# A change to a kernel

A Trainium2 kernel in Tile. Each change is traced through the code before it is run; then its result is given, and at the end why.

## The inputs

From the reference program:

~~~python
D_MODEL = 1024
BATCH = 1
SEQ = 256
DEPTH = 1
ATT_HEAD_DIM = 128
ATT_HEADS = 8
ATT_WIDTH = ATT_HEADS * ATT_HEAD_DIM
MOBA_BLOCK = 256
MOBA_TOPK = 3
MOBA_QCHUNK = 64
REL_BUCKETS = 32
REL_MAX_DIST = 2048
MLSTM_HEADS = 4
MLSTM_WIDTH = D_MODEL
MLSTM_HEAD_DIM = MLSTM_WIDTH // MLSTM_HEADS
MLSTM_CHUNK = 64
QKV_BLOCK = 4
CONV_WIDTH = 4
MIX_WIDTH = ATT_WIDTH + MLSTM_WIDTH
IN_COLS = 4 * ATT_WIDTH + 2 * MLSTM_WIDTH
RMS_EPS = 1e-6
LN_EPS = 1e-5
kernel_name = "hymba_moba_mlstm_sandwich"
_first_inputs = setup_inputs
_narrow_inputs = setup_inputs
~~~

The reference program's inputs, by name, type and shape:

~~~text
x: float32 [1, 256, 1024]
rel_bias: float32 [32, 8]
g_pre: float32 [1, 1024]
g_post: float32 [1, 1024]
w_in: float32 [1, 1024, 6144]
conv_w: float32 [1, 4, 1024]
conv_b: float32 [1, 1024]
wq_m: float32 [1, 256, 4, 4]
wk_m: float32 [1, 256, 4, 4]
wv_m: float32 [1, 256, 4, 4]
w_if: float32 [1, 3072, 8]
b_if: float32 [1, 8]
mh_norm: float32 [1, 1024]
skip: float32 [1, 1024]
w_out: float32 [1, 2048, 1024]
~~~

## The kernel

This version passes the check below.

~~~python
import math
from contextlib import ExitStack
import numpy as np
import concourse.bass as bass
import concourse.tile as tile
from concourse import mybir
from concourse._compat import with_exitstack
F32 = mybir.dt.float32
F32R = mybir.dt.float32r
AF = mybir.ActivationFunctionType
OP = mybir.AluOpType
PSUM = bass.MemoryType.PSUM
DRAM = bass.MemoryType.DRAM
P = 128
D = 1024
S = 256
KT = D // P
AH = 8
MH = 4
EH = 256
NEG = -1.0e30
REL_BUCKETS = 32
REL_MAX_DIST = 2048
RMS_EPS = 1e-6
LN_EPS = 1e-5
WAKE = 11
VWAIT = 1
CONV = (1, 3, 4, 5)
GATES = 9
PBUF = 2
HEADS = 18
HSTEP = 2
ASTEP = 3
YOUNG = (28, 31)
TALL = 32 + MH
FIRST = ((23, 16, 22), (21, 17, 20), (12, 14, 18), (13, 15, 19),
         (8, 6, 10), (9, 7, 11), (2, 0, 4), (3, 1, 5))
def dram(ap, offset, dims):
    return bass.AP(tensor=ap.tensor, offset=ap.offset + offset, ap=[list(d) for d in dims])
@with_exitstack
def hybrid_layer(ctx, tc, x, xw, small, wide, bias_t, g_post, w_in, w_out, out):
    nc = tc.nc
    pe, act, dve, pool = nc.tensor, nc.scalar, nc.vector, nc.gpsimd
    cst = ctx.enter_context(tc.tile_pool(name="cst", bufs=1))
    def pad(n):
        cst.tile([P, n // 4], F32, name="pad%d" % n)
    wts = ctx.enter_context(tc.tile_pool(name="wts", bufs=3))
    wrk = ctx.enter_context(tc.tile_pool(name="wrk", bufs=2))
    psm = ctx.enter_context(tc.tile_pool(name="psm", bufs=8, space=PSUM))
    drm = ctx.enter_context(tc.tile_pool(name="drm", bufs=1, space=DRAM))
    ctx.enter_context(tc.manual_schedule())
    def bank(name):
        return psm.tile([P, 512], F32, tag="bank", name=name)
    def raw_tile(name):
        return wts.tile([P, 2048], F32, tag="raw", name=name)
    def half_kb(name, n):
        return wrk.tile([P, n], F32, tag="kb2", name=name, bufs=6)
    chunks = CHUNKS
    NIN = len(chunks)
    NALL = NIN + 8
    raws, his, los = {}, {}, {}
    def part_of(n, tag):
        o = 32 if n < NIN and chunks[n][:2] in (("v", 1), ("v", 2)) else 0
        return wts.tile([P, 2048 + 64], F32R, tag=tag, name="%s%d" % (tag, n))[:, o:o + 2048]
    def load_part(n, a, b):
        if n not in raws:
            raws[n] = raw_tile("raw%d" % n)
        src = dram(w_in, n * P * 2048 + a, [[2048, P], [1, b - a]]) if n < NIN else \
            dram(w_out, (n - NIN) * P * 2048 + a, [[2048, P], [1, b - a]])
        nc.sync.dma_start(raws[n][:, a:b], src)
    def load(n):
        if n < NALL:
            load_part(n, 0, 2048)
    def split_hi(n, i, parts=2):
        if n >= NALL:
            return
        if i == 0:
            his[n] = part_of(n, "hi")
        w = 2048 // parts
        sl = slice(i * w, (i + 1) * w)
        act.copy(his[n][:, sl], raws[n][:, sl])
    def split_lo(n, i, parts=2):
        if n >= NALL or n < 0:
            return
        if i == 0:
            los[n] = part_of(n, "lo")
        w = 2048 // parts
        sl = slice(i * w, (i + 1) * w)
        dve.tensor_tensor(los[n][:, sl], raws[n][:, sl], his[n][:, sl].bitcast(F32), OP.subtract)
    order = ORDER
    big = ctx.enter_context(tc.tile_pool(name="big", bufs=1))
    def big_pad(n, gaps=[]):
        gaps.append(n)
        big.tile([P, n // 4], F32, name="gap%d" % len(gaps))
    first = big.tile([P, 6144 + 8], F32, name="first")
    def third(i):
        return first[:, 2048 * i:2048 * (i + 1)].rearrange("p (k s) -> p k s", s=S)
    def block(part, k, n=1):
        o = 256 * FIRST[k][part]
        return first[:, o:o + 256 * n]
    def load_first(a, b):
        nc.sync.dma_start(first[:, a:b], dram(xw, a, [[6152, P], [1, b - a]]))
    sm = cst.tile([P, NSMALL], F32, name="sm")
    cols, wb, blk, sel, bif = (sm[:, o:o + n] for o, n in SMALL)
    wb = wb.rearrange("p (i t o) -> p i t o", i=3, o=4)
    for a, b in ((5632, 6152), (5120, 5632), (4096, 5120), (3072, 4096), (1536, 3072), (0, 1536)):
        load_first(a, b)
    load(2)
    nc.sync.dma_start(sm, small)
    ones = cst.tile([P, 256], F32, name="ones")
    pad(384)
    pad(32)
    dve.memset(ones, 1.0)
    hhi = cst.tile([P, KT, S], F32R, name="hhi")
    hlo = cst.tile([P, KT, S], F32R, name="hlo")
    ident = cst.tile([P, P], F32, name="ident")
    pool.affine_select(ident, ones[:, 0:P], pattern=[[1, P]], compare_op=OP.is_equal, fill=0.0,
                       base=0, channel_multiplier=-1)
    nhalf = cst.tile([P, 2], F32, name="nhalf")
    pool.memset(nhalf, -0.5)
    wake = wrk.tile([P, 2], F32, name="wake")
    act.activation(wake, ones[:, 0:2], AF.Silu)
    def stay_awake(n):
        wk = bank("wake")
        one = nc.const_aps.tensor(1.0, [P, P])
        for _ in range(n):
            pe.matmul(wk[:, 0:P], one, one, start=True, stop=True)
    stay_awake(WAKE)
    gcol = first[:, 6144:]
    xc = third(1)
    big_pad(96)
    sq = big.tile([P, 4, 2, S], F32, tag="ym0", name="sq")
    big_pad(192)
    part = big.tile([P, S], F32, tag="ym1v", name="part")
    def rms_squares(q):
        xq = first[:, 5120:6144].rearrange("p (i t s) -> p i t s", i=2, t=2)[:, :, 0, :] \
            if q == 0 else block(2, 2 * q, 2).rearrange("p (k s) -> p k s", s=S)
        act.activation(sq[:, q], xq, AF.Square)
    def rms_add(q):
        dve.tensor_tensor(sq[:, 0], sq[:, 0], sq[:, q], OP.add)
    def scale_and_split(q):
        if q == 0:
            for n in range(2):
                his[n] = part_of(n, "hi")
                los[n] = part_of(n, "lo")
        def scale(k):
            act.activation(hhi[:, k, :], block(2, k), AF.Copy, scale=gcol[:, k:k + 1])
            dve.scalar_tensor_tensor(hlo[:, k, :], block(2, k), gcol[:, k:k + 1],
                                     hhi[:, k, :].bitcast(F32), op0=OP.mult, op1=OP.subtract)
        def split(n, k, blocks):
            sl, w = slice(256 * k, 256 * (k + blocks)), block(n, k, blocks)
            act.copy(his[n][:, sl], w)
            dve.tensor_tensor(los[n][:, sl], w, his[n][:, sl].bitcast(F32), OP.subtract)
        k = 2 * q
        if q == 0:
            for i in range(2):
                scale(i)
                split(0, i, 1)
        else:
            scale(k)
            scale(k + 1)
            split(0, k, 2)
        split(1, k, 2)
    rcol = cst.tile([P, 2], F32, name="rcol")
    rbc = cst.tile([P, S], F32, name="rbc")
    def rms_sums():
        ss = bank("ss")
        for t in range(2):
            pe.matmul(ss[:, 2 * t:2 * t + 2], part[:, t * P:(t + 1) * P], ones[:, 0:2],
                      start=True, stop=True)
        return ss
    def rms_root(ss):
        dve.tensor_scalar(rcol, ss[:, 0:4].rearrange("p (t i) -> p t i", i=2)[:, :, 0], 1.0 / D,
                          RMS_EPS, op0=OP.mult, op1=OP.add)
        pool.tensor_tensor(rcol, rcol, nhalf, OP.pow)
    def rms_diag():
        dg = half_kb("dg", S)
        for t in range(2):
            dve.tensor_scalar(dg[:, t * P:(t + 1) * P], ident, rcol[:, t:t + 1], None, op0=OP.mult)
        return dg
    def rms_spread(dg):
        rp = bank("rp")
        pe.matmul(rp[:, 0:S], ones[:, 0:P], dg, start=True, stop=True)
        dve.tensor_copy(rbc, rp[:, 0:S])
    wgt = cst.tile([P, 16, 32], F32, name="wgt")
    bd = big.tile([P, 16, P], F32R, tag="ym0", name="bd").bitcast(F32)
    bda, bdv = bd[:, 0:8, :], bd[:, 8:16, :]
    bias = None
    big_pad(224)
    xma = big.tile([P, 6, S + 3], F32, tag="xm", name="xma")
    big_pad(192)
    xms = xma, big.tile([P, 2, S + 3], F32, tag="xmv", name="xmb")
    def xm(f, n=1):
        t, f = (xms[0], f) if f < 6 else (xms[1], f - 6)
        return t[:, f, :] if n == 1 else t[:, f:f + n, :]
    big_pad(32)
    v1h = big.tile([P, 2, MH, EH + 2], F32R, tag="v1", name="v1h")
    v1l = big.tile([P, 2, MH, EH + 2], F32R, name="v1l")
    big_pad(32)
    tmp = big.tile([P, 1288], F32, tag="ym1", name="tmp")
    tmpv = big.tile([P, 576], F32, tag="ym1v", name="tmpv")
    big_pad(64)
    wkr = tmp[:, 0:128]
    wifr = tmp[:, 128:896].rearrange("p (i n) -> p i n", i=3)
    nc.sync.dma_start(tmp[:, 0:896], wide)
    load(3)
    load(4)
    def setup_early():
        for t in xms:
            pool.memset(t[:, :, 0:3], 0.0)
        for v, one in ((v1h, 1.0), (v1l, 0.0)):
            v = v.bitcast(F32)
            pool.memset(v[:, :, :, EH:EH + 1], one)
            pool.memset(v[:, :, :, EH + 1:], 0.0)
        pool.memset(wgt, 0.0)
    def setup():
        qk = half_kb("qk", 128).rearrange("p (t j o) -> p t j o", j=4, o=4)
        dve.tensor_tensor(qk, wb[:, 0].unsqueeze(2).to_broadcast([P, 8, 4, 4]),
                          wkr.rearrange("p (t j o) -> p t j o", j=4, o=4), OP.mult)
        aqk = cst.tile([P, 8, 4], F32, name="aqk")
        dve.tensor_reduce(aqk, qk, axis=mybir.AxisListType.X, op=OP.add)
        dve.tensor_scalar(aqk, aqk, EH ** -0.5, None, op0=OP.mult)
        for t in range(8):
            for dst, src in ((bda, aqk), (bdv, wb[:, 2])):
                pool.tensor_tensor(dst[:, t, :].rearrange("p (m j) -> p m j", j=4),
                                   src[:, t, :].unsqueeze(1).to_broadcast([P, 32, 4]),
                                   blk.unsqueeze(2).to_broadcast([P, 32, 4]), OP.mult)
        yield 1
        weff = tmpv[:, 384:576].rearrange("p (i t g) -> p i t g", i=3, g=8)
        for i in range(3):
            wf = half_kb("wf", 256).rearrange("p (t g o) -> p t g o", g=8, o=4)
            dve.tensor_tensor(wf, wb[:, i].unsqueeze(2).to_broadcast([P, 8, 8, 4]),
                              wifr[:, i].rearrange("p (t o g) -> p t g o", g=8, o=4), OP.mult)
            dve.tensor_reduce(weff[:, i], wf, axis=mybir.AxisListType.X, op=OP.add)
            yield 1
        dve.tensor_tensor(wgt[:, 0:8, 0:8], weff[:, 0], weff[:, 1], OP.add)
        dve.tensor_copy(wgt[:, 8:16, 0:8], weff[:, 2])
    side = []
    def spawn(gen, at):
        side.append([at, gen])
    def run_side(slot):
        for item in side[::-1 if slot in YOUNG or slot >= 2 * NIN else 1]:
            if item[0] <= slot:
                wait = next(item[1], None)
                if wait is None:
                    side.remove(item)
                else:
                    item[0] = slot + wait
    ymh = yml = None
    dl = cst.tile([P, MH, 384], F32, name="dl")
    gc = cst.tile([P, 4, MH], F32, name="gc")
    qp = u = None
    def conv(c, ps):
        dve.tensor_tensor(xm(2 * c, 2)[:, :, 3:], ps, rb2, OP.mult)
        yield CONV[c]
        cv = half_kb("cv", 512).rearrange("p (i n) -> p i n", n=S)
        for i in range(2):
            f = 2 * c + i
            act.activation(cv[:, i], xm(f)[:, 0:S], AF.Copy, scale=cols[:, 8 + f:9 + f])
        yield 1
        for i in range(2):
            f = 2 * c + i
            for j in range(1, 4):
                dve.scalar_tensor_tensor(cv[:, i], xm(f)[:, j:j + S],
                                         cols[:, 8 + 8 * j + f:9 + 8 * j + f], cv[:, i],
                                         op0=OP.mult, op1=OP.add)
            yield 1
            act.activation(xc[:, f, :], cv[:, i], AF.Silu, bias=cols[:, 40 + f:41 + f])
        yield VWAIT
        vps = bank("vps").rearrange("p (t n) -> p t n", n=EH)
        places = [(t, i) for t in range(2) for i in range(2)]
        for t, i in places[::-1] if c == 1 else places:
            f = 2 * c + i
            pe.matmul(vps[:, t, i * P:(i + 1) * P], xm(f)[:, 3 + t * P:3 + (t + 1) * P],
                      bdv[:, f, :], start=True, stop=True)
        act.copy(v1h[:, :, c, 0:EH], vps)
        yield 1
        dve.tensor_tensor(v1l[:, :, c, 0:EH], vps, v1h[:, :, c, 0:EH].bitcast(F32), OP.subtract)
        qps = bank("qps").rearrange("p (a n) -> p a n", n=S)
        for i in range(2):
            pe.matmul(qps[:, i, :], bda[:, 2 * c + i, :], xc[:, 2 * c + i, :], start=True, stop=True)
        act.copy(qp[:, 2 * c:2 * c + 2, :], qps)
    pad(512)
    def row(name):
        return cst.tile([MH, S], F32, name=name)
    def gates():
        gp = bank("gp")
        for n in range(16):
            g = n % 4
            rhs = xc[:, n, :] if n < 8 else xm(n - 8)[:, 3:]
            pe.matmul(gp[32 * g:32 * g + 32, 0:S], wgt[:, n, :], rhs, start=n < 4, stop=n >= 12,
                      tile_position=(0, 32 * g))
        gsb = half_kb("gsb", S)
        act.copy(gsb, gp[:, 0:S])
        yield 1
        gif = bank("gif")
        pe.matmul(gif[0:TALL, 0:S], sel, gsb, start=True, stop=True)
        fb, lf, fc, ar = [row(n) for n in ("fb", "lf", "fc", "ar")]
        mx, gd = lf, fb
        dve.tensor_scalar(fb, gif[32:TALL, 0:S], bif[32:TALL, 1:2], None, op0=OP.add)
        dve.scalar_tensor_tensor(lf, fb, -1.0, fb, op0=OP.mult, op1=OP.min)
        yield 1
        act.activation(lf, lf, AF.Exp)
        act.activation(lf, lf, AF.Ln, bias=1.0)
        yield 1
        dve.scalar_tensor_tensor(lf, fb, 0.0, lf, op0=OP.min, op1=OP.subtract)
        dve.tensor_tensor_scan(fc, ones[0:MH, :], lf, 0.0, OP.mult, OP.add)
        dve.scalar_tensor_tensor(ar, gif[0:MH, 0:S], bif[0:MH, 0:1], fc, op0=OP.add, op1=OP.subtract)
        dve.tensor_tensor_scan(mx, ones[0:MH, :], ar, 0.0, OP.mult, OP.max)
        dve.tensor_tensor(fb, fc, mx, OP.add)
        dve.tensor_scalar(mx, mx, -1.0, None, op0=OP.mult)
        yield 1
        act.activation(gd, fb, AF.Exp, scale=-1.0)
        mdr = drm.tile([MH, S], F32, name="mdr")
        nc.gpsimd.dma_start(mdr, mx)
        nc.gpsimd.dma_start(dl[:, :, 0:S], dram(mdr, 0, [[0, P], [S, MH], [1, S]]))
        nc.gpsimd.dma_start(dl[:, :, S:], dram(mdr, P, [[0, P], [S, MH], [1, P]]))
        for o in (0, S):
            pool.affine_select(dl[:, :, o:o + P], dl[:, :, o:o + P], pattern=[[0, MH], [1, P]],
                               compare_op=OP.is_ge, fill=NEG, base=0, channel_multiplier=-1)
        yield 1
        cp = bank("cp")
        for i, (src, t) in enumerate(((ar, 0), (ar, 1), (gd, 0), (gd, 1))):
            pe.transpose(cp[:, 4 * i:4 * i + 4], src[:, t * P:(t + 1) * P], ident[0:MH, 0:MH])
        dve.tensor_copy(gc, cp[:, 0:16].rearrange("p (a h) -> p a h", h=MH))
    def mlstm_head(h):
        act.activation(dl[:, h, 0:S], dl[:, h, 0:S], AF.Exp, bias=gc[:, 0, h:h + 1])
        act.activation(dl[:, h, S:], dl[:, h, S:], AF.Exp, bias=gc[:, 1, h:h + 1])
        yield 1
        sp = bank("sp")
        for i in range(2):
            f = 2 * h + i
            pe.matmul(sp[:, 0:S], xc[:, f, 0:P], qp[:, f, :], start=i == 0, stop=i == 1)
        for i in range(2):
            f = 2 * h + i
            pe.matmul(sp[:, S:384], xc[:, f, P:], qp[:, f, P:], start=i == 0, stop=i == 1)
        g = half_kb("gmat", 384)
        dve.tensor_tensor(g, sp[:, 0:384], dl[:, h, :], OP.mult)
        yield 1
        gh = wrk.tile([P, 2, 384], F32R, name="gsplit", bufs=PBUF)
        act.copy(gh[:, 0], g)
        yield 1
        dve.tensor_tensor(gh[:, 1], g, gh[:, 0].bitcast(F32), OP.subtract)
        yield 1
        st = wrk.tile([P, 2, 6], F32, name="st")
        mv = wrk.tile([P, 2, 2], F32, name="mv")
        den = wrk.tile([P, 2], F32, name="den")
        nps = []
        for t in range(2):
            n = bank("nps")
            for i, (a, b) in enumerate(((0, v1h), (1, v1h), (0, v1l))):
                for s in range(t + 1):
                    o = S if s else t * P
                    pe.matmul(n[:, 0:EH + 2], gh[:, a, o:o + P], b[:, s, h, :],
                              start=i == 0 and s == 0, stop=i == 2 and s == t)
            nps.append(n)
        for t in range(2):
            dve.bn_stats(st[:, t, :], nps[t][:, 0:EH])
            dve.tensor_copy(den[:, t:t + 1], nps[t][:, EH:EH + 1])
            dve.bn_aggr(mv[:, t, :], st[:, t, :])
        al = wrk.tile([P, 2], F32, name="al")
        dve.scalar_tensor_tensor(al, den, -1.0, gc[:, 2:4, h], op0=OP.mult, op1=OP.max)
        dve.tensor_tensor(al, al, den, OP.max)
        dve.scalar_tensor_tensor(al, al, LN_EPS, al, op0=OP.mult, op1=OP.mult)
        dve.tensor_tensor(al, al, mv[:, :, 1], OP.add)
        pool.tensor_tensor(al, al, nhalf, OP.pow)
        be = wrk.tile([P, 2], F32, name="be")
        dve.scalar_tensor_tensor(be, mv[:, :, 0], -1.0, al, op0=OP.mult, op1=OP.mult)
        yield 1
        hn = wrk.tile([P, 2, EH], F32, name="hn", bufs=1)
        for t in range(2):
            act.activation(hn[:, t, :], nps[t][:, 0:EH], AF.Identity, bias=be[:, t:t + 1],
                           scale=al[:, t:t + 1])
        for e in range(2):
            f = 2 * h + e
            pool.tensor_scalar(u[:, f, :], xc[:, f, :], cols[:, 56 + f:57 + f], None, op0=OP.mult)
        yield 1
        ht = bank("ht").rearrange("p (e n) -> p e n", n=S)
        for e in range(2):
            for t in range(2):
                pe.transpose(ht[:, e, t * P:(t + 1) * P], hn[:, t, e * P:(e + 1) * P], ident)
        for e in range(2):
            f = 2 * h + e
            dve.scalar_tensor_tensor(u[:, f, :], ht[:, e, :], cols[:, 48 + f:49 + f], u[:, f, :],
                                     op0=OP.mult, op1=OP.add)
    gs, yah = {}, {}
    yal = cst.tile([P, 8, S], F32R, name="yal")
    pad(64)
    ym = {}
    gq = {}
    rb2 = rbc.unsqueeze(1).to_broadcast([P, 2, S])
    def attend(h):
        g, v0 = gq[h // 2]
        qt, kt, v1 = g[0], g[1], g[2]
        i = h % 2
        sp = bank("as")
        pe.matmul(sp[:, 0:S], qt[:, i, P:], kt[:, i, :], start=True, stop=True)
        pe.matmul(sp[:, S:384], qt[:, i, 0:P], kt[:, i, 0:P], start=True, stop=True)
        e = half_kb("ae", 384)
        mn = wrk.tile([P, 2], F32, name="amn")
        rs = wrk.tile([P, 2], F32, name="ars")
        parts = ((0, 0, S), (1, S, 384))
        for a, o, z in parts:
            dve.tensor_tensor_reduce(e[:, o:z], sp[:, o:z], bias[:, h, S - (z - o):], -1.0, 3.0e38,
                                     OP.add, OP.min, mn[:, a:a + 1])
        yield 1
        for a, o, z in parts:
            act.activation(e[:, o:z], e[:, o:z], AF.Exp, scale=-1.0, bias=mn[:, a:a + 1],
                           accum_out=rs[:, a:a + 1])
        yield 1
        dve.reciprocal(rs, rs)
        for a, o, z in parts:
            dve.tensor_scalar(e[:, o:z], e[:, o:z], rs[:, a:a + 1], None, op0=OP.mult)
        yield 1
        tp = bank("atp")
        for n, o in enumerate((S, 0, P)):
            pe.transpose(tp[:, n * P:(n + 1) * P], e[:, o:o + P], ident)
        pt = wrk.tile([P, 2, S], F32R, tag="gsplit", name="apt", bufs=PBUF)
        p1 = half_kb("ap1", P)
        act.copy(pt[:, 0], tp[:, 0:S])
        act.copy(p1, tp[:, S:384])
        yield 1
        dve.tensor_tensor(pt[:, 1], tp[:, 0:S], pt[:, 0].bitcast(F32), OP.subtract)
        yield 1
        op = bank("ao")
        vs = slice(i * P, (i + 1) * P)
        for n, (a, b) in enumerate(((0, 0), (1, 0), (0, 1))):
            pe.matmul(op[:, 0:S], v0[:, a, vs], pt[:, b], start=n == 0, stop=False)
        pe.matmul(op[:, P:S], v1[:, vs], p1, start=False, stop=True)
        y = half_kb("ay", S)
        dve.tensor_tensor(y, op[:, 0:S], gs[h], OP.mult)
        yield 1
        yah[h] = big.tile([P, S], F32R, tag="ya%d" % h, name="yah")
        act.copy(yah[h], y)
        yield 1
        dve.tensor_tensor(yal[:, h, :], y, yah[h].bitcast(F32), OP.subtract)
    def gate_a(c, ps):
        g = half_kb("g", 512).rearrange("p (a n) -> p a n", n=S)
        dve.tensor_tensor(g, ps, rb2, OP.mult)
        yield 1
        for i in range(2):
            h = 2 * c + i
            gs[h] = big.tile([P, S], F32, tag="ya%d" % h, name="gs")
            act.activation(gs[h], g[:, i], AF.Silu)
    def gate_z(c, ps):
        if c == 0:
            ym["h"] = big.tile([P, 8, S], F32R, tag="v1", name="ymh")
            ym["l"] = big.tile([P, 8, S], F32R, tag="ym0", name="yml")
        z = half_kb("zs", 512).rearrange("p (a n) -> p a n", n=S)
        dve.tensor_tensor(z, ps, rb2, OP.mult)
        yield 1
        act.activation(z, z, AF.Silu)
        f = slice(2 * c, 2 * c + 2)
        yield 1
        dve.tensor_tensor(z, z, u[:, f, :], OP.mult)
        yield 1
        act.copy(ym["h"][:, f, :], z)
        yield 1
        dve.tensor_tensor(ym["l"][:, f, :], z, ym["h"][:, f, :].bitcast(F32), OP.subtract)
    def evacuate(n, ps, slot):
        kind, c, _ = chunks[n]
        if kind == "m":
            spawn(conv(c, ps), slot)
            if c == 3:
                spawn(gates(), slot + GATES)
                for h in range(MH):
                    spawn(mlstm_head(h), slot + HEADS + HSTEP * h)
        elif kind == "z":
            spawn(gate_z(c, ps), slot)
        else:
            if kind == "g":
                spawn(gate_a(c, ps), slot)
            elif kind == "q":
                tag = ("ym1", "xm")[c % 2]
                g = big.tile([P, 5 * S + 8], F32, tag=tag, name="qkv")
                gq[c] = ([g[:, o:o + 2 * S].rearrange("p (i s) -> p i s", s=S) for o in (0, 2 * S)] +
                         [g[:, 4 * S + 8:]], big.tile([P, 2, S], F32R, tag=tag + "v", name="v0"))
                dve.scalar_tensor_tensor(gq[c][0][0], ps, P ** -0.5, rb2, op0=OP.mult, op1=OP.mult)
            elif kind == "k":
                dve.tensor_tensor(gq[c][0][1], ps, rb2, OP.mult)
            else:
                g, v = gq[c]
                act.activation(v[:, 0], ps[:, 0], AF.Copy, scale=rcol[:, 0:1])
                act.activation(g[2], ps[:, 1], AF.Copy, scale=rcol[:, 1:2])
                dve.scalar_tensor_tensor(v[:, 1], ps[:, 0], rcol[:, 0:1], v[:, 0].bitcast(F32),
                                         op0=OP.mult, op1=OP.subtract)
                spawn(attend(2 * c), slot + 1)
                spawn(attend(2 * c + 1), slot + ASTEP)
    def project(ps, n, m, ks, first, last):
        hi = his[n].rearrange("p (k c) -> p k c", c=256)
        lo = los[n].rearrange("p (k c) -> p k c", c=256)
        pairs = ((hi, hhi), (hi, hlo), (lo, hhi))
        for j in ks:
            wt, ht = pairs[j]
            for k in range(KT):
                a, b = wt[:, k, m * P:(m + 1) * P], ht[:, k, :]
                if chunks[n][0] == "v":
                    a, b = ht[:, k, m * P:(m + 1) * P], wt[:, k, :]
                pe.matmul(ps[:, m, :], a, b, start=first and j == ks[0] and k == 0,
                          stop=last and j == ks[-1] and k == KT - 1)
    def project_group(ps, n, q):
        hi = his[n].rearrange("p (k c) -> p k c", c=256)
        lo = los[n].rearrange("p (k c) -> p k c", c=256)
        pairs = ((hi, hhi), (hi, hlo), (lo, hhi))
        todo = [(j, k) for j in range(3) for k in (2 * q, 2 * q + 1)]
        if n == q == 0:
            todo.sort(key=lambda t: t[1])
        for j, k in todo:
            wt, ht = pairs[j]
            for i in range(2):
                pe.matmul(ps[:, i, :], wt[:, k, i * P:(i + 1) * P], ht[:, k, :],
                          start=k == 0 and i == 0 and j == 0,
                          stop=k == 7 and i == 1 and j == 2, skip_group_check=True)
    def split_next(n, m):
        split_hi(n + 2, m)
        if m == 0:
            split_lo(n + 1, 1)
        else:
            split_lo(n + 2, 0)
        if m == 0:
            load(n + 4)
    setup_early()
    def proj_bank():
        return bank("proj").rearrange("p (m n) -> p m n", n=S)
    done = [(n, proj_bank()) for n in range(2)]
    for q in range(4):
        scale_and_split(q)
        for n, ps in done:
            project_group(ps, n, q)
    for i in range(2):
        split_hi(2, i)
        split_lo(2, i)
    for q in range(4):
        rms_squares(q)
        if q:
            rms_add(q)
    dve.tensor_tensor(part, sq[:, 0, 0], sq[:, 0, 1], OP.add)
    slot = 4
    spawn(setup(), slot + 2)
    for n in range(2, NIN):
        ps = proj_bank()
        for m in range(2):
            if n == 2 and m == 0:
                project(ps, n, m, (0, 1, 2), True, True)
                split_hi(3, 0)
                split_hi(3, 1)
                split_lo(3, 0)
                load(5)
            elif n == 2:
                project(ps, n, m, (0,), True, False)
                rms_root(rms_sums())
                dg = rms_diag()
                project(ps, n, m, (1, 2), False, True)
                split_lo(3, 1)
                split_hi(4, 0)
                split_hi(4, 1)
                split_lo(4, 0)
                load(6)
            elif n == 3 and m == 0:
                project(ps, n, m, (0,), True, False)
                rms_spread(dg)
                qp = u = third(0)
                for _ in range(2):
                    evacuate(*done.pop(0), slot)
                run_side(slot)
                project(ps, n, m, (1, 2), False, True)
                split_next(n, m)
            else:
                while done:
                    evacuate(*done.pop(0), slot)
                run_side(slot)
                project(ps, n, m, (0, 1, 2), True, True)
                split_next(n, m)
            slot += 1
        done.append((n, ps))
        if n == 2:
            bias = third(2)
            nc.sync.dma_start(bias, bias_t.rearrange("p (h k) -> p h k", k=S))
    pieces = ((0, 0, 512), (0, 512, 512), (1, 0, 512), (1, 512, 256), (1, 768, 256))
    acc = []
    def multiply_out(j, p):
        n = NIN + j
        t, c, w = pieces[p]
        for i in range(2):
            f = (order[j] + i) % 8
            yh, yl = (yah[f], yal[:, f]) if order[j] < 8 else (ym["h"][:, f], ym["l"][:, f])
            for q, (yt, wt) in enumerate(((yh, his[n]), (yl, his[n]), (yh, los[n]))):
                for o in range(0, w, S):
                    pe.matmul(acc[p][:, o:o + S], yt[:, t * P:(t + 1) * P],
                              wt[:, i * D + c + o:i * D + c + o + S],
                              start=j == 0 and i == 0 and q == 0 and o == 0,
                              stop=j == 7 and i == 1 and q == 2 and o + S == w,
                              skip_group_check=True)
    steps = [(((j,), (0, 1)), ((j,), (2, 3, 4))) for j in range(6)]
    steps += [(((6,), (0, 1)), ((7,), (0, 1))), (((6, 7), (2,)), ((6, 7), (3, 4)))]
    xr = go = None
    def finish(p, first, last):
        t, c, w = pieces[p]
        a = acc[p][:, 0:w]
        sq = half_kb("sq", 512)
        act.activation(sq[:, 0:w], a, AF.Square, accum_out=ss[t][:, p:p + 1])
        if last:
            act.activation(rt[t], ss[t][:, p:p + 1], AF.Sqrt, bias=ms[t], scale=1.0 / D)
        else:
            dve.tensor_scalar(ms[t], ss[t][:, p:p + 1], 1.0 / D, RMS_EPS if first else ms[t],
                              op0=OP.mult, op1=OP.add)
        dve.tensor_tensor(ob[:, t, c:c + w], a, go[:, c:c + w], OP.mult)
        if last:
            dve.reciprocal(ms[t], rt[t])
    def store(t, c, w, queue):
        o = ob[:, t, c:c + w]
        dve.scalar_tensor_tensor(o, o, ms[t], xr[:, t, c:c + w], op0=OP.mult, op1=OP.add)
        queue.dma_start(dram(out, t * P * D + c, [[D, P], [1, w]]), o)
    ss = [wrk.tile([P, 8], F32, name="oss") for _ in range(2)]
    ms = [wrk.tile([P, 1], F32, name="oms") for _ in range(2)]
    rt = [s[:, 7:8] for s in ss]
    for j in range(8):
        for m in range(2):
            while done:
                evacuate(*done.pop(0), slot)
            run_side(slot)
            if not acc:
                acc = [bank("acc%d" % p) for p in range(5)]
            js, ps = steps[j][m]
            for p in ps:
                for jj in js:
                    multiply_out(jj, p)
                if j == 7 and m == 0:
                    finish(0, True, False)
                    finish(1, False, True)
                    store(0, 0, 512, nc.sync)
                    store(0, 512, 512, nc.sync)
                elif j == 7:
                    finish(p - 1, p == 3, False)
            split_next(NIN + j, m)
            slot += 1
        if j == 3:
            xr = first[:, 2048:4096].rearrange("p (t d) -> p t d", d=D)
            nc.sync.dma_start(xr, dram(x, 0, [[D, P], [P * D, 2], [1, D]]))
            go = big.tile([P, D], F32, tag="ym1", name="go")
            nc.sync.dma_start(go[:, 0:D], dram(g_post, 0, [[0, P], [1, D]]))
            ob = first[:, 0:2048].rearrange("p (t d) -> p t d", d=D)
    assert not side
    finish(4, False, True)
    store(1, 0, 384, nc.sync)
    store(1, 384, 384, nc.scalar)
    store(1, 768, 256, nc.sync)
CHUNKS = [("m", c, 4 * D + 256 * c) for c in range(4)]
CHUNKS += [("g", c, 3 * D + 256 * c) for c in range(4)]
for _pr in range(4):
    if _pr == 3:
        CHUNKS += [("z", c, 5 * D + 256 * c) for c in range(4)]
    CHUNKS += [(kind, _pr, base + 256 * _pr) for kind, base in (("q", 0), ("k", D), ("v", 2 * D))]
ORDER = [8, 10, 12, 14, 0, 2, 4, 6]
SMALL = ((0, 64), (64, 96), (160, 32), (192, 36), (228, 2))
NSMALL = 232
_OUT = ((1, S, D), "float32")
def _distance_buckets():
    half = REL_BUCKETS // 2
    to = np.full(384, -1)
    for n in range(256):
        b = n
        if n >= half:
            b = half + int(math.log(n / half) / math.log(REL_MAX_DIST / half) * (REL_BUCKETS - half))
        to[n] = min(b, REL_BUCKETS - 1)
    return to[P + np.arange(P)[:, None] - np.arange(S)[None, :]]
def _layouts(x, rel_bias, g_pre, g_post, w_in, conv_w, conv_b, wq_m, wk_m, wv_m, w_if, b_if,
             mh_norm, skip, w_out):
    f32 = np.float32
    out = {"x": np.ascontiguousarray(x)}
    w = w_in.reshape(4, 2, P, 6 * D).transpose(2, 0, 1, 3)
    parts = [w[:, :, :, c:c + 256].reshape(P, 8, 256) for _, _, c in CHUNKS[0:2]]
    parts.append(x.reshape(S, 8, P).transpose(2, 1, 0))
    xw = np.empty((P, 6152), f32)
    for k, places in enumerate(FIRST):
        for part, i in zip(parts, places):
            xw[:, 256 * i:256 * (i + 1)] = part[:, k]
    xw[:, 6144:] = g_pre.reshape(8, P).T
    out["xw"] = xw
    small = np.zeros((P, NSMALL), f32)
    small[:, 8:40] = conv_w.reshape(32, P).T
    small[:, 40:48] = conv_b.reshape(8, P).T
    small[:, 48:56] = mh_norm.reshape(8, P).T
    small[:, 56:64] = skip.reshape(8, P).T
    for i, w in enumerate((wq_m, wk_m, wv_m)):
        small[:, 64 + 32 * i:96 + 32 * i] = w.reshape(8, P, 4).transpose(1, 0, 2).reshape(P, 32)
    small[:, 160:192] = np.arange(P)[:, None] // 4 == np.arange(32)[None, :]
    for i in range(2):
        small[:, 192 + 32 * i:196 + 32 * i] = \
            np.arange(P)[:, None] % 32 == 4 * i + np.arange(4)[None, :]
        small[32 * i:32 * i + MH, 228 + i] = b_if.reshape(2, MH)[i]
    out["small"] = small
    wide = np.empty((P, 896), f32)
    of = np.arange(P) // 4
    wide[:, 0:128] = wk_m.reshape(8, 32, 16).transpose(1, 0, 2).reshape(32, 128)[of]
    wide[:, 128:] = w_if.reshape(24, 32, 32).transpose(1, 0, 2).reshape(32, 768)[of]
    out["wide"] = wide
    rows = np.concatenate([rel_bias, np.full((1, AH), NEG, f32)])
    out["bias"] = rows[_distance_buckets()].transpose(0, 2, 1).reshape(P, AH * S).astype(f32)
    out["g_post"] = np.ascontiguousarray(g_post)
    w = w_in.reshape(KT, P, 6 * D)
    out["w_in"] = np.stack([w[:, :, c:c + 256].transpose(1, 0, 2).reshape(P, 2048)
                            for _, _, c in CHUNKS])
    w = w_out.reshape(16, P, D)
    out["w_out"] = np.stack([w[j:j + 2].transpose(1, 0, 2).reshape(P, 2048) for j in ORDER])
    return out
def kernel(**inputs):
    import concourse.bacc as _bacc
    import concourse.tile as _tile
    from concourse.bass_utils import run_bass_kernel_spmd as _run
    nc = _bacc.Bacc("TRN2", target_bir_lowering=False, num_devices=1)
    arrays, args = {}, []
    for name, a in _layouts(**{k: np.asarray(v) for k, v in inputs.items()}).items():
        a = np.ascontiguousarray(a)
        arrays["in_%s_dram" % name] = a
        args.append(nc.dram_tensor("in_%s_dram" % name, a.shape, mybir.dt.from_np(a.dtype),
                                   kind="ExternalInput").ap())
    args.append(nc.dram_tensor("out_0_dram", _OUT[0], F32, kind="ExternalOutput").ap())
    with _tile.TileContext(nc) as tc:
        hybrid_layer(tc, *args)
    r = _run(nc, [arrays], core_ids=[0])
    return r.results[0]["out_0_dram"]
~~~

## The check

Each version is built for the chip and then run in the instruction-level simulator with its race detector on. The run must end, and the outputs must be finite and agree with the reference within bounds. A version can fail by a data race, a semaphore race, a deadlock, NaN or inf, wrong values, a read of memory that it has not written, or a refusal by the build. The simulator fills memory that was never written with NaN and refuses most reads of bytes that still belong to an earlier tile. Tile gives a tile its slot at its first write; tiles of one tag take their slots in the order in which the code first writes them, while other ready work may be reordered; a deadlock over slots is found when the kernel is built. The race detector takes semaphore waits and drains, with what follows from them, as order. Queue order serves between TensorE's matmuls and transposes, except in the row-tile case below; on another engine it does not order a compute instruction's write after an earlier compute instruction's read, whatever the distance. It also counts as data races, when nothing orders them, two engines on one PSUM bank and 32-partition quadrant, reads included; two matmuls from different row tiles of one tiling mode into one bank and quadrant; and two Pool instructions in which different Q7 cores both read or both write the same 16 partitions, the cores being counted from each operand's start partition. A wait on an engine's compute instruction covers its earlier compute instructions. Most reads of SBUF or PSUM bytes last written under another tensor's name are refused, padding included.

## Change 1, to the kernel above

~~~diff
--- before.py
+++ after.py
@@ -31,6 +31,7 @@
 HEADS = 18
 HSTEP = 2
 ASTEP = 3
+TWINS = (2, 3)
 YOUNG = (28, 31)
 TALL = 32 + MH
 FIRST = ((23, 16, 22), (21, 17, 20), (12, 14, 18), (13, 15, 19),
@@ -103,7 +104,8 @@
     sm = cst.tile([P, NSMALL], F32, name="sm")
     cols, wb, blk, sel, bif = (sm[:, o:o + n] for o, n in SMALL)
     wb = wb.rearrange("p (i t o) -> p i t o", i=3, o=4)
-    for a, b in ((5632, 6152), (5120, 5632), (4096, 5120), (3072, 4096), (1536, 3072), (0, 1536)):
+    for a, b in ((5632, 6152), (5120, 5632), (4096, 5120), (3072, 4096), (2048, 3072),
+                 (1536, 2048), (0, 1536)):
         load_first(a, b)
     load(2)
     nc.sync.dma_start(sm, small)
@@ -424,9 +426,14 @@
         yield 1
         op = bank("ao")
         vs = slice(i * P, (i + 1) * P)
+        twin = i == 1 and h // 2 in TWINS
+        if twin:
+            pe.matmul(op[:, P:S], v1[:, vs], p1, start=True, stop=False, skip_group_check=True)
         for n, (a, b) in enumerate(((0, 0), (1, 0), (0, 1))):
-            pe.matmul(op[:, 0:S], v0[:, a, vs], pt[:, b], start=n == 0, stop=False)
-        pe.matmul(op[:, P:S], v1[:, vs], p1, start=False, stop=True)
+            pe.matmul(op[:, 0:S], v0[:, a, vs], pt[:, b], start=n == 0 and not twin,
+                      stop=n == 2 and twin, skip_group_check=True)
+        if not twin:
+            pe.matmul(op[:, P:S], v1[:, vs], p1, start=False, stop=True, skip_group_check=True)
         y = half_kb("ay", S)
         dve.tensor_tensor(y, op[:, 0:S], gs[h], OP.mult)
         yield 1
@@ -485,7 +492,7 @@
                 dve.scalar_tensor_tensor(v[:, 1], ps[:, 0], rcol[:, 0:1], v[:, 0].bitcast(F32),
                                          op0=OP.mult, op1=OP.subtract)
                 spawn(attend(2 * c), slot + 1)
-                spawn(attend(2 * c + 1), slot + ASTEP)
+                spawn(attend(2 * c + 1), slot + (1 if c in TWINS else ASTEP))
     def project(ps, n, m, ks, first, last):
         hi = his[n].rearrange("p (k c) -> p k c", c=256)
         lo = los[n].rearrange("p (k c) -> p k c", c=256)
~~~

### Trace

1. The diff, hunk by hunk.
 - `TWINS = (2, 3)` is a new host tuple.
 - The `load_first` list cuts (1536, 3072) into (2048, 3072) and (1536, 2048): one more DMA on `nc.sync` into tile `first`.
 - In `attend`, for odd heads of pairs 2 and 3, the `p1` matmul into `op[:, P:S]` goes first with start=True. The three `v0` matmuls follow with start=False, and the last of them has stop=True. All get `skip_group_check=True`. Bank `ao` is touched.
 - `spawn(attend(2 * c + 1), ...)` uses slot + 1 for c in 2, 3 instead of slot + 3. This touches tags `kb2` (6), `gsplit` (2), `amn`/`ars` (2) and `bank` (8).

2. The load split. The list covers 5632-6152, 5120-5632, 4096-5120, 3072-4096, 2048-3072, 1536-2048 and 0-1536, with no hole or overlap. Does any reader straddle the new edge at 2048? For q=2, `FIRST` gives blocks 8,9 (2048-2560), 6,7 (1536-2048) and 10,11 (2560-3072). For q=3 it gives 2,3, 0,1 and 4,5, all below 1536. No block read straddles the edge. Source and destination offsets are both a, so the bytes match `xw`.

3. Could the extra DMA upset semaphores? The code writes no semaphores itself; Tile makes them. Nine sync DMAs now precede `wide` instead of eight, and the passing code already queued `wide`, `load(3)` and `load(4)` behind its eight. Each reader waits on the DMA whose bytes it reads, and the pieces are disjoint. No fault appears.

4. Accumulation for a twin head. `pe.matmul(op[:, P:S], v1[:, vs], p1, start=True ...)` has M=128 and N=128. The Trainium skill's PSUM page says a first matmul clears the bits of the whole 2 KiB bank over the quadrants it writes, here all four. Columns 128-255 are then set; 0-127 are clear.
 The n=0 matmul over `op[:, 0:S]` has start=False. It overwrites 0-127, whatever stale data lies there, and adds to 128-255, since the rule works by element. n=1 and n=2 add everywhere. The sum equals the old one up to rounding order.
 `project_group` already uses one start per bank with an untouched half. Its writes are uniform per matmul, while here one matmul meets both bit states; the elementwise rule covers that.

5. Non-twin heads: `start=n == 0 and not twin` is True at n=0, `stop=n == 2 and twin` is False, and the tail matmul keeps start=False, stop=True. These are the same flags as before, with the check skipped.
 Operands: `p1` is written by `act.copy` two stages earlier and `v1` by the activation in `evacuate`, so the moved read has its writer before it. The dtype pairs (F32 with F32, F32R with F32R) are unchanged. All these matmuls have K=128, so no second row tile enters the bank.

6. Slots. From chunk 3 on, chunk n evacuates at slot 2n+2. `v` of pair 2 is chunk 16, at slot 34; heads 4 and 5 both run 35 to 42. `v` of pair 3 is chunk 23, at slot 48; heads 6 and 7 both run 49 to 56. Stages: score s, exp s+1, normalise s+2, transpose s+3, low split s+4, output s+5, `yah` s+6, `yal` s+7.

7. `gsplit`, 2 slots: can two `apt` tiles at slot 38 wait on something later? Head 3 of the mLSTM starts at 32, writes `gh` at 34 and reads it last at 36. `apt` of head 3 is written at 34 and last read at 36. Both slots are free by 38; heads 4 and 5 take them and read last at 40. Heads 6 and 7 write at 52 and finish at 54. The demand is exactly two and is met.

8. `kb2`, 6 slots, in first-write order with lives: `gmat` 33-35, `ap1`3 34-36, `ay`2 34-36, `ae`4 35-38, `ae`5 35-38, `ay`3 36-38, `zs`0 36-40, `ap1`4 38-40, `ap1`5 38-40, `zs`1 38-42, `ay`4 40-42, `ay`5 40-42, `zs`2 40-44, `zs`3 42-46.
 Test each against the sixth before it:
 - `ae`4 and `ae`5 need `gmat`2 and `ae`3, done by 34.
 - `ay`3 needs `ap1`2 (34).
 - `zs`0 needs `gmat`3 (35).
 - `ap1`4 and `ap1`5 need `ap1`3 and `ay`2 (36).
 - `zs`1 needs `ae`4, whose transposes come earlier in slot 38, because the list runs forward and the gate was appended later.
 - `ay`4 needs `ae`5 (38), and `ay`5 needs `ay`3 (38).
 - `zs`2 needs `zs`0, whose last subtract runs in slot 40 ahead of it.
 - `zs`3 needs `ap1`4 (40).
 Every release precedes its claim in code order, so no cycle forms. From 49 on only two heads use the tag until `finish`, at slot 62.

9. `amn` and `ars`, 2 slots each: heads 4 and 5 write `mn` at 35 and read it at 36; `rs` is written at 36 and last read at 37. Head 3's were done by 33. Each pair fits exactly.

10. Banks up to 42: `atp`3, `op`2, `ps`17, `as`4, `as`5, two `nps`, `op`3, `ps`18, `ht`, `atp`4, `atp`5, `ps`19, `op`4, `op`5, `ps`20. The eighth before `atp`4 is `ps`17 (read at 36), before `atp`5 `as`4 (35), before `ps`19 `as`5 (35), and before `op`4 an `nps` (37). All are freed earlier.

11. Banks from 48 on: five `acc` banks stay to the end, leaving three. `as`7 and `as`6 at 49 are read in that stage, before `acc` 2-4 are first written. At 52 both `atp` tiles live until 53, so 5+2=7. At 54 two `op` banks again make 7. Reversed order at slots from 48 only swaps the two heads. Eight suffice.

12. Tile reuse by pair: tag `ym1` of pair 2 is last read at 40 and `go` claims it after slot 55; pair 3's `xm` is read to 54 with no later claimant. `gs` is read at s+5 and `yah` claims its slot at s+6, per head. `yah[7]` exists from 55, and order 6 is multiplied from slot 61. `bias` in `first` is read at 49; `xr` and `ob` use other thirds.

13. Weighing: the tightest new uses are the two `gsplit` slots at 38 and `zs`1 behind `ae`4, closed by the forward list order. The riskiest new access is the n=0 `v0` matmul across mixed written bits, closed by the start=True on `op[:, P:S]`, which clears the whole bank first. No fault was found; the forecast is a pass.

Verdict before the run: it passes the check (chance of passing: 90 in 100).

### Result

The version passed the check. It also gave the right result on a Trainium2 chip.

## Why change 1 passed

A near version deadlocked:

~~~text
DeadlockException: Deadlock detected!
Tile apt_1538 (needed by I-1540, InstTensorCopy from kernel.py::420) is waiting for a slot of tag 'gsplit' of pool 'wrk' (bufs=2); all of that tag's slots are held by apt_1530, gsplit_1522.
Tile raw21_1695 (needed by I-1696, InstDMACopy from kernel.py::70) is waiting for a slot of tag 'raw' of pool 'wts' (bufs=3); all of that tag's slots are held by raw18_1311, raw19_1437, raw20_1569.
If the tiles on a line above must be live at the same time, raise bufs= for their tag or give some of them another tag.
  line 719, in kernel: with _tile.TileContext(nc) as tc:
~~~

From that version to this one:

~~~diff
--- before.py
+++ after.py
@@ -31,5 +31,6 @@
 HEADS = 18
 HSTEP = 2
-ASTEP = 1
+ASTEP = 3
+TWINS = (2, 3)
 YOUNG = (28, 31)
 TALL = 32 + MH
@@ -104,5 +105,6 @@
     cols, wb, blk, sel, bif = (sm[:, o:o + n] for o, n in SMALL)
     wb = wb.rearrange("p (i t o) -> p i t o", i=3, o=4)
-    for a, b in ((5632, 6152), (5120, 5632), (4096, 5120), (3072, 4096), (1536, 3072), (0, 1536)):
+    for a, b in ((5632, 6152), (5120, 5632), (4096, 5120), (3072, 4096), (2048, 3072),
+                 (1536, 2048), (0, 1536)):
         load_first(a, b)
     load(2)
@@ -425,7 +427,12 @@
         op = bank("ao")
         vs = slice(i * P, (i + 1) * P)
+        twin = i == 1 and h // 2 in TWINS
+        if twin:
+            pe.matmul(op[:, P:S], v1[:, vs], p1, start=True, stop=False, skip_group_check=True)
         for n, (a, b) in enumerate(((0, 0), (1, 0), (0, 1))):
-            pe.matmul(op[:, 0:S], v0[:, a, vs], pt[:, b], start=n == 0, stop=False)
-        pe.matmul(op[:, P:S], v1[:, vs], p1, start=False, stop=True)
+            pe.matmul(op[:, 0:S], v0[:, a, vs], pt[:, b], start=n == 0 and not twin,
+                      stop=n == 2 and twin, skip_group_check=True)
+        if not twin:
+            pe.matmul(op[:, P:S], v1[:, vs], p1, start=False, stop=True, skip_group_check=True)
         y = half_kb("ay", S)
         dve.tensor_tensor(y, op[:, 0:S], gs[h], OP.mult)
@@ -486,5 +493,5 @@
                                          op0=OP.mult, op1=OP.subtract)
                 spawn(attend(2 * c), slot + 1)
-                spawn(attend(2 * c + 1), slot + ASTEP)
+                spawn(attend(2 * c + 1), slot + (1 if c in TWINS else ASTEP))
     def project(ps, n, m, ks, first, last):
         hi = his[n].rearrange("p (k c) -> p k c", c=256)
~~~

The easiest place to break was tag `gsplit`, two slots (`PBUF = 2`) shared by `gh` and `apt`. What keeps it right is `slot + (1 if c in TWINS else ASTEP)` with `TWINS = (2, 3)`.

In the near version `ASTEP = 1` starts both heads of every pair together. Pair 1's `v` is chunk 13, evacuated at slot 28, so heads 2 and 3 would both start at 29 and claim `apt` at 32. Head 2 of the mLSTM starts at 30 and also claims at 32, ahead of them in `side`; its matmuls read until 34. The second `apt` then finds `gh` and the first `apt` holding both slots. The message shows this: `apt_1538` waits on `apt_1530` and `gsplit_1522`. It does not name the heads, so slot 32 is likely; `raw21_1695` is probably a consequence.

Here pair 1's second head starts at 31 and claims at 34, after that slot's code has emitted head 2's reads and the first `apt`'s. Pair 2 claims at 38 and pair 3 at 52, after the last `gh` read at 36. The rule, that a tile waits while every slot of its tag is held, comes from the message. The matmul reorder is sound: start clears the written bits, not the data, of the whole bank (the Trainium skill's PSUM page), and the chip gave the right result.

The trace in hindsight. Step 7 decided it: two `apt` at 38 and at 52, with the two tiles before each pair finished at 36 and at 40.

Step 8, "in first-write order": it puts "`ap1`3 34-36, `ay`2 34-36", but at slot 34 `attend(2)` precedes `attend(3)` in `side`, so `ay` of head 2 comes first. The releases it tests stay the same.

Step 10 lists "`atp`3, `op`2", where `op`2 is first, and omits the mLSTM head 2 `ht` at 36. So "the eighth before `atp`4 is `ps`17" is false: it is `as`4. Before `atp`5 stands `as`5, and before `ps`19 that `ht`. All are freed earlier, so the conclusion holds.

The result settles the doubt on mixed written bits in step 4, on chip as well.

To carry over. When coroutines are started closer together, list for each slot who claims and who last reads every shared tag, in list order. Check each pair against the other users active then, here the mLSTM heads on `gsplit`.
